# A change to a kernel

A Trainium2 kernel in raw Bass. Each change is traced through the code before it is run; then its result is given, and at the end why.

## The inputs

From the reference program:

~~~python
D_MODEL = 1024
BATCH = 1
SEQ = 512
DEPTH = 1
MIX_WIDTH = D_MODEL
GMLP_WIDTH = MIX_WIDTH // 2
RWKV_WIDTH = MIX_WIDTH - GMLP_WIDTH
HEAD_DIM = 64
GMLP_HEADS = GMLP_WIDTH // HEAD_DIM
RWKV_HEADS = RWKV_WIDTH // HEAD_DIM
CHUNK = 128
DECAY_LORA = 32
ICLR_LORA = 32
GATE_LORA = 96
RWKV_PROJ = 3 * RWKV_WIDTH + DECAY_LORA + ICLR_LORA + GATE_LORA
IN_WIDTH = 2 * GMLP_WIDTH + RWKV_PROJ
N_GROUPS = 4
EXPERTS_PER_GROUP = 8
N_EXPERTS = N_GROUPS * EXPERTS_PER_GROUP
TOP_K = 2
EXPERT_HIDDEN = 512
MOE_BLOCK = 128
RMS_EPS = 1e-6
LN_EPS = 1e-5
GN_EPS = 64e-5
DEPTH_2 = 2
PLE_DIM = 256
N_EVEN = (DEPTH_2 + 1) // 2
N_ODD = DEPTH_2 // 2
SSD_HEADS = 16
SSD_HEAD_DIM = 64
SSD_INNER = SSD_HEADS * SSD_HEAD_DIM
SSD_GROUPS = 2
SSD_HPG = SSD_HEADS // SSD_GROUPS
SSD_STATE = 128
SSD_CONV = 4
SSD_CHUNK = 128
SSD_XBC = SSD_INNER + 2 * SSD_GROUPS * SSD_STATE
SC_DIM = 1024
SC_CONV = 3
MIX_IN = SSD_INNER + SSD_XBC + SSD_HEADS + 3 * SC_DIM
MIX_OUT = SSD_INNER + SC_DIM
def setup_inputs(seed=0):
    out = dict(first_inputs(seed))
    for name, value in second_inputs(seed + 1).items():
        if name != "x":
            out[name + "_2"] = value
    return out
def setup_inputs(seed=0):
    import zlib
    import numpy as np
    out = dict(_drawn_inputs(seed))
    spreads = {}
    factors = {'ada_b': 4.974,
     'norm1_g': 3.462,
     'gmlp_ln_w': 7.621,
     'gmlp_ln_b': 29.05,
     'gmlp_bs': 3.46,
     'rwkv_w2': 6.962,
     'rwkv_a0': 2.727,
     'rwkv_k_k': 26.138,
     'rwkv_k_a': 5.449,
     'rwkv_gn_w': 27.071,
     'rwkv_gn_b': 46.335,
     'norm2_g': 3.524,
     'router_group_b': 8.0,
     'router_expert_b': 22.628,
     'ssd_conv_b_2': 8.0,
     'ssd_d_2': 4.399,
     'ssd_norm_w_2': 29.595,
     'b_qkv_2': 8.0,
     'attn_sinks_2': 8.0,
     'b_o_2': 5.052,
     'b_ple_gate_2': 8.0}
    for name, (base, spread) in spreads.items():
        noise = np.random.default_rng([zlib.crc32(name.encode()), seed]).standard_normal(out[name].shape)
        drawn = base * np.exp(spread * noise) if base else spread * noise
        out[name] = jnp.asarray(drawn.astype(out[name].dtype))
    for name, factor in factors.items():
        out[name] = (out[name] * factor).astype(out[name].dtype)
    return out
~~~

## The kernel

This version passes the check below. Parts that the changes do not touch are left out, as marked.

~~~python
from contextlib import ExitStack
import numpy as np
import concourse.bass as bass
from concourse import mybir
ALU = mybir.AluOpType
ACT = mybir.ActivationFunctionType
AX = mybir.AxisListType
F32 = mybir.dt.float32
I32 = mybir.dt.int32
F32R = mybir.dt.float32r
P = 128
SEQ = 512
D = 1024
KT = D // P
NCH = SEQ // P
HD = 64
LEVELS = 7
RAW = 4
RING = 8
UNIT = 2048
N_EXP = 32
# ... lines 22 to 29 left out
FT = FF // P
# ... lines 31 to 83 left out
def cols(lo, hi):
    return slice(lo, hi)
# ... lines 86 to 105 left out
def dense_plan():
# ... lines 107 to 109 left out
    def mat(group, key, layer, columns, k0=0, nk=KT):
        n = len(range(*columns.indices(1 << 20))) if isinstance(columns, slice) else len(columns)
        unit(group, nk, n, lambda a: rows(a[key][layer], k0, nk, columns))
# ... lines 113 to 116 left out
    for name, lo in (("zu", 0), ("r", 1024), ("k", 1536), ("v", 2048)):
# ... lines 118 to 123 left out
    for j in range(4):
        mat(("w_out", j), "w_out", 0, cols(256 * j, 256 * j + 256))
    n_first = len(plan)
# ... lines 127 to 137 stand in the diff
        mat(("mix_out", j), "w_out_mix_2", 0, cols(256 * j, 256 * j + 256), 8 * h)
    def ffn(layer):
# ... lines 140 to 160 left out
PLAN, N_FIRST = dense_plan()
MOE_UNITS = 6 * N_EXP
SPLIT_UNITS = [i for i, p in enumerate(PLAN) if p[0][0] not in ("ada",)]
SPLIT_NO = {i: n for n, i in enumerate(SPLIT_UNITS)}
# ... lines 165 to 167 left out
GROUPS = [g for g in dict.fromkeys(p[0] for p in PLAN) if g[0] not in ("ada", "zv")]
GROUPS = [("zv", 0), ("zv", 1)] + [q for g in GROUPS for q in ([(*g, h) for h in range(4)] if g[0] == "ple_w" else [g])]
GROUP_NO = {g: i for i, g in enumerate(GROUPS)}
def aux_plan():
# ... lines 172 to 191 left out
    a += [("ss", 2), ("sb", 2), ("lg",), ("lt",)] + [("ht", m, h) for m in range(4) for h in range(2)] + [("rank",), ("idx",)]
    a += [("comb", k) for k in range(4)]
    a += [("da_t",), ("last",)]
# ... lines 195 to 203 stand in the diff
            for i in range(N_ATT + 3):
                a += [("sc", i)] if i < N_ATT else []
                a += [("pt", i - 2)] if 2 <= i < N_ATT + 2 else []
                a += [("pv", i - 3)] if i >= 3 else []
        for which in ("mix", "ffn"):
            a += [("lnm", which, layer), ("lnv", which, layer), ("lnb", which, layer)]
    return a
AUX = aux_plan()
AUX_NO = {name: i for i, name in enumerate(AUX)}
# ... lines 213 to 216 left out
    for layer in range(2):
# ... lines 218 to 232 left out
        self.eng, self.sem, self.n = eng, sem, 0
# ... lines 234 to 239 left out
def build(nc, x_t, params, w_dense, p_t, w_moe, out_t, stop=None):
    ctx = ExitStack()
    with ctx:
        at_byte = [SBUF_AT]
        def sb(name, cols_):
            at = at_byte[0]
            at_byte[0] += -(-cols_ * 4 // 32) * 32
            return nc.alloc_sbuf_tensor_at(name, [P, cols_], F32, offset=at)
        sem = Named(nc, ctx)
# ... lines 249 to 252 left out
        reset = sb("reset", SEQ)
        mod = sb("mod", 48)
        gain = sb("gain", 64)
# ... lines 256 to 258 left out
        psD = ctx.enter_context(nc.psum_tensor("psD", [P, 2, 2, 512], F32))
        psA = ctx.enter_context(nc.psum_tensor("psA", [P, 4, 512], F32))
        ident, ones, blk = (masks[:, P * i:P * i + P] for i in range(3))
# ... lines 262 to 265 left out
        def pc(name, j=None, n=1):
            lo, w = PCOL[name]
            return par[:, lo:lo + w] if j is None else par[:, lo + j:lo + j + n]
        def flat(lo, n):
            return arena[:, lo:lo + n]
        def area(lo, tiles):
            return arena[:, lo:lo + tiles * SEQ].rearrange("p (k t) -> p k t", k=tiles)
        X, H, YC = area(0, 8), area(4096, 8), area(8192, 8)
# ... lines 274 to 285 left out
        stat = small[:, 0:4]
        AR = HF.rearrange("p (j c a t) -> p j c a t", j=4, c=4, a=2)
        def ring_of(u, nk, nco):
            lo = (u % RAW) * UNIT
            return ring[:, lo:lo + nk * nco].rearrange("p (k n) -> p k n", k=nk)
        def bank(name):
            return psA[:, AUX_NO[name] % 4, :]
        def dbank(group):
            return psD[:, GROUP_NO[group] % 2, :, :]
        def ready(eng, name):
            eng.wait_ge(sem("aux_ready"), AUX_NO[name] + 1)
        def freed(name):
            return sem(f"aux_free{AUX_NO[name] % 4}")
        def group_ready(eng, group):
            eng.wait_ge(sem("units_done"), last_unit(("zv",) if group[0] == "zv" else group) + 1)
        def group_freed(group):
            return sem(f"pair_free{GROUP_NO[group] % 2}")
# ... lines 303 to 322 left out
            def enter(self, group):
                self(last_unit(("zv",) if group[0] == "zv" else group) + 1)
            def leave(self, group):
                self(last_unit(("zv",) if group[0] == "zv" else group) + 2)
        def part_ready(eng, name, k):
            eng.wait_ge(sem("x_lo"), PART_NO[(name, k)] + 1)
# ... lines 329 to 351 left out
        MB = 8192
        HT = flat(MB, 4096).rearrange("p (m d) -> p m d", m=4)
        msmall = flat(MB + 4096, 2560)
        at = [0]
# ... lines 356 to 480 left out
        PRE2 = flat(MB + 22528, 512)
# ... lines 482 to 517 left out
        def moe_act(act, step, root, ahead, x_hi):
# ... lines 519 to 554 left out
            def body(E):
                first = E.e == 0
                last = E.e == N_EXP - 1
# ... lines 558 to 589 left out
            act.activation(YS[(N_EXP - 1) % 2], y_banks, ACT.Copy).then_inc(sem("y_copied"), 1)
# ... lines 591 to 593 left out
            with act.If(n_over > 0):
                with act.Fori(0, MAX_OVER) as b:
                    act.wait_ge(sem("o_xt"), b + 1)
                    act.activation(XO, x_banks, ACT.Copy).then_inc(sem("o_xe"), 1)
# ... lines 598 to 600 left out
                    act.activation(YS[0], y_banks, ACT.Copy).then_inc(sem("o_ys"), 1)
# ... lines 602 to 613 left out
                    root(small[:, P * (m - 1):P * m])
            root(small[:, P * 3:P * 4])
# ... lines 616 to 627 stand in the diff
            ready(dve, sb2)
            for k in range(KT):
                dve.scalar_tensor_tensor(H[:, k, :], X[:, k, :], gain[:, k:k + 1], bank(sb2),
# ... lines 631 to 660 left out
            dve.tensor_tensor(E2, M2, M1, ALU.subtract).then_inc(sem("logit_diff"), 1)
# ... lines 662 to 699 left out
            for h in range(2):
                hs_ = slice(4 * h, 4 * h + 4)
# ... lines 702 to 729 left out
            def body(E):
                first = E.e == 0
                last = E.e == N_EXP - 1
# ... lines 733 to 781 left out
            for k in range(KT + 1):
# ... lines 783 to 785 left out
                if k >= 1:
                    x_lo("x0", k - 1, X0_P, X[:, k - 1, :])
# ... lines 788 to 798 stand in the diff
            keep_clock(out, 5)
            rw = pc("router_w").rearrange("p (k e) -> p k e", k=KT)
# ... lines 801 to 825 left out
            def x_rows(count, buf, signal):
# ... lines 827 to 829 left out
                mm.then_inc(sem(signal), 1)
# ... lines 831 to 837 left out
            def down(tiles):
# ... lines 839 to 885 left out
            def body(E):
                first = E.e == 0
                last = E.e == N_EXP - 1
# ... lines 889 to 956 left out
        YS2, BC = area(4096, 16), area(12288, 4)
        XDT = flat(14336, 4096).rearrange("p (c n) -> p c n", c=4)
        HIN = [flat(18432 + 1024 * c, 1024) for c in range(3)]
        DT = [flat(21504 + 512 * i, 512) for i in range(8)]
        SELH = flat(21504, 2048).rearrange("p (h t) -> p h t", h=16)
        GB = [flat(25600 + 512 * i, 512) for i in range(4)]
# ... lines 963 to 972 stand in the diff
        Z_P = parts(18432, 27648, 8)
        YS_HI = [area_r(lo, n)[:, k, :] for lo, n in ((18432, 8), (22528, 6), (31744, 2)) for k in range(n)]
        YS_LO = area_r(4096, 16)
        X_P = parts(4096, 8192, 8)
# ... lines 977 to 979 left out
        SQ2K = area(26624, 8)
# ... lines 981 to 999 left out
        def ln_part(n):
            return BC[:, 0, :] if n == 0 else SQ2K[:, 7, :]
# ... lines 1002 to 1018 left out
        def second_act(act, step, root, ahead, x_hi):
            for j in range(8):
                g = ("sc_ch", j)
                ahead.enter(g)
                group_ready(act, g)
                if j >= 2:
# ... lines 1025 to 1030 stand in the diff
                    ahead.enter(g)
                    group_ready(act, g)
                dst = YS2[:, q, :] if q < 8 else BC[:, q - 8, :]
                act.activation(dst, dbank(g)[:, b, :], ACT.Identity, scale=pc("conv_w", 36 + q),
                               bias=pc("conv_b", q)).then_inc(sem("conv_a"), 1)
                act.wait_ge(sem("conv_b"), q + 1)
# ... lines 1037 to 1059 stand in the diff
                    act.activation(GB[h % 4], GB[h % 4], ACT.Exp).then_inc(sem("seg_exp"), 1)
                else:
                    act.activation(CE[h % 4], bank(n_), ACT.Exp)
                    for c in range(4):
                        cs = slice(P * c, P * c + P)
                        ins = act.activation(GB[h % 4][:, cs], bank(n_)[:, cs], ACT.Relu, bias=acst[:, c, h:h + 1],
                                             scale=-1.0)
                    ins.then_inc(freed(n_), 1)
                    act.wait_ge(freed(n_), AUX_NO[n_] // 4 + 1)
# ... lines 1069 to 1075 stand in the diff
                g = ("z", j // 2)
                if j % 2 == 0:
# ... lines 1078 to 1081 left out
                act.activation(ZT[j % 4], dbank(g)[:, j % 2, :], ACT.Silu).then_inc(sem("z_silu"), 1)
# ... lines 1083 to 1087 left out
            for j in range(8):
                act.wait_ge(sem("z_mul"), j + 1)
                act.activation(SQK[:, j, :], YS2[:, j, :], ACT.Square).then_inc(sem("y_sq"), 1)
# ... lines 1091 to 1097 left out
            def layer_norm(n, root_done=lambda: None, part_done=lambda k: None):
                for k in range(KT):
                    act.wait_ge(sem("ln_c"), KT * n + k + 1)
                    act.activation(SQ2K[:, k, :], X[:, k, :], ACT.Square).then_inc(sem("ln_sq"), 1)
                root(stat)
                root_done()
                which, layer = ("mix", "ffn")[n % 2], n // 2
# ... lines 1105 to 1112 left out
            for layer in range(2):
# ... lines 1114 to 1167 left out
                for j in range(FT):
# ... lines 1169 to 1173 left out
                    act.activation(SGT[j % 2], dbank(g)[:, 0, :], ACT.Silu).then_inc(sem("ffn_silu"), 1)
# ... lines 1175 to 1181 left out
                def ple_copy(h):
# ... lines 1183 to 1186 left out
                    ins.then_inc(group_freed(g), 1)
# ... lines 1188 to 1196 left out
                for j in range(4):
# ... lines 1198 to 1203 left out
                    ins.then_inc(group_freed(g), 1)
                    ahead.leave(g)
                    if layer == 0:
# ... lines 1207 to 1213 stand in the diff
                g = ("sc_ch", j)
                ahead.enter(g)
# ... lines 1216 to 1218 left out
                dve.tensor_tensor(pr, GB[j % 2], dbank(g)[:, 1, :], ALU.mult).then_inc(sem("sc_prod"), 1)
# ... lines 1220 to 1222 left out
                step(dve.tensor_scalar(y, pr, pc("sc_w", 16 + j), None, ALU.mult))
                for t in (1, 2):
# ... lines 1225 to 1230 stand in the diff
                    ahead.enter(g)
                    group_ready(dve, g)
                step(dve.tensor_tensor(YS2[:, 8 + j, :], YS2[:, 8 + j, :], dbank(g)[:, j % 2, :], ALU.mult))
# ... lines 1234 to 1239 stand in the diff
                if b == 0:
                    ahead.enter(g)
                dve.wait_ge(sem("conv_a"), q + 1)
                for t in (1, 2, 3):
                    step(dve.scalar_tensor_tensor(dst[:, t:SEQ], dbank(g)[:, b, 0:SEQ - t],
                                                  pc("conv_w", 12 * (3 - t) + q), dst[:, t:SEQ], ALU.mult, ALU.add))
                dve.nop().then_inc(sem("conv_b"), 1)
# ... lines 1247 to 1290 stand in the diff
                    ready(dve, n_)
                    take(n_, dve.tensor_tensor(
# ... lines 1293 to 1296 left out
            for g in range(2):
                n_ = ("cb", g)
                ready(dve, n_)
                take(n_, dve.tensor_tensor(CBM[g].rearrange("p (c t) -> p c t", c=4),
# ... lines 1301 to 1336 stand in the diff
                ins.then_inc(sem("seg"), 1)
            def head_end(h):
# ... lines 1339 to 1352 left out
            def ys_lo(j):
                part_hi_ready(dve, "ys", j)
                dve.tensor_tensor(YS_LO[:, j, :], YS2[:, j, :], YS_HI[j], ALU.subtract)\
                   .then_inc(sem("x_lo"), 1)
            for j in range(8):
# ... lines 1358 to 1363 left out
                dve.tensor_tensor(YS2[:, j, :], YS2[:, j, :], ZT[j % 4], ALU.mult).then_inc(sem("z_mul"), 1)
# ... lines 1365 to 1380 left out
            def layer_norm(n):
                which, layer = ("mix", "ffn")[n % 2], n // 2
                m_, v_, b_ = (((t, which, layer)) for t in ("lnm", "lnv", "lnb"))
                ready(dve, m_)
                for k in range(KT):
                    dve.scalar_tensor_tensor(X[:, k, :], bank(m_), -1.0 / D, X[:, k, :], ALU.mult, ALU.add)\
# ... lines 1387 to 1394 stand in the diff
                for k in range(KT + 1):
                    if k < KT:
                        dve.scalar_tensor_tensor(X[:, k, :], X[:, k, :], pc(f"ln_{which}_g", 8 * layer + k),
                                                 bank(b_), ALU.mult, ALU.mult).then_inc(sem("ln_s"), 1)
                    if k >= 1:
                        part_hi_ready(dve, (("gu", "ple")[n % 2], layer), k - 1)
                        dve.scalar_tensor_tensor(X_P[1][:, k - 1, :], X[:, k - 1, :],
                                                 pc(f"ln_{which}_b", 8 * layer + k - 1), X_P[0][:, k - 1, :],
                                                 ALU.add, ALU.subtract).then_inc(sem("x_lo"), 1)
# ... lines 1404 to 1406 left out
            def residual(groups, scale, signal, src=None):
                for j in range(8):
# ... lines 1409 to 1414 left out
                    dve.scalar_tensor_tensor(X[:, j, :], X[:, j, :], scale,
                                             dbank(g)[:, j % 2, :] if src is None else src[j % 2],
                                             ALU.mult, ALU.add).then_inc(sem(signal), 1)
                    counts[signal] += 1
                    dve.wait_ge(sem(signal), counts[signal])
                    if src is not None:
# ... lines 1421 to 1427 stand in the diff
                else:
                    attention(dve, step, take, done_with, ahead)
# ... lines 1430 to 1433 left out
                for half in range(2):
                    for j in GATE_TILES[half]:
# ... lines 1436 to 1444 left out
                        dve.tensor_tensor(HID_P[1][:, j % HS, :], TH[j % 2], HID_P[0][:, j % HS, :],
                                          ALU.subtract).then_inc(sem("x_lo"), 1)
# ... lines 1447 to 1456 left out
                for j in range(4):
                    g = ("ple_g", layer, j)
                    ahead.enter(g)
                    dve.wait_ge(group_freed(g), GROUP_NO[g] // 2 + 1)
# ... lines 1461 to 1475 left out
        def attention(dve, step, take, done_with, ahead):
# ... lines 1477 to 1514 left out
            def norm(i):
# ... lines 1516 to 1519 left out
                dve.wait_ge(freed(("sc", i)), AUX_NO[("sc", i)] // 4 + 1)
# ... lines 1521 to 1524 left out
            for i in range(N_ATT + 1):
                if i < N_ATT:
# ... lines 1527 to 1543 stand in the diff
                cs = slice(P * c, P * c + P)
                pe.transpose(out[:, 16 * c:16 * c + 16], DT[7][0:16, cs], ident[0:16, 0:16])
# ... lines 1546 to 1551 stand in the diff
                for g in range(2):
                    mm = pe.transpose(out[:, P * g:P * g + P], BC[:, g, P * c:P * c + P], ident)
# ... lines 1554 to 1564 left out
                    mm = pe.matmul(out[:, cs], BC[:, g, cs], BC[:, 2 + g, cs], start=True, stop=True)
                filled(mm)
# ... lines 1567 to 1577 stand in the diff
            spread(1)
            pe.wait_ge(sem("hin"), 1)
            for j in range(8):
# ... lines 1581 to 1587 stand in the diff
                    h = 2 * j + o_
                    for c in range(4):
                        cs = slice(P * c, P * c + P)
                        dst = out[HD * o_:HD * o_ + HD, cs]
                        mm = pe.matmul(dst, XDT[:, c, HD * h:HD * h + HD], GB[h % 4][:, cs], start=True, stop=(c == 0))
# ... lines 1593 to 1601 stand in the diff
            mix_out(0, 0, "ys")
            for g in range(2):
# ... lines 1604 to 1610 left out
            xr = tile_of(X_P)
# ... lines 1612 to 1627 left out
            def layer_norm(n):
                which, layer = ("mix", "ffn")[n % 2], n // 2
# ... lines 1630 to 1636 left out
                if which == "ffn":
                    ple(layer, 1)
# ... lines 1639 to 1645 stand in the diff
                    ple(layer, 2)
                    ple(layer, 3)
            for layer in range(2):
# ... lines 1649 to 1702 left out
                for half in range(2):
                    for j in GATE_TILES[half]:
                        dense(("gu", layer, j), xr, at=("gu", layer) if j == 0 else None)
                    for j in range(4):
                        dense(("down", layer, half, j),
                              lambda k: (HID_P[0][:, k % HS, :], HID_P[1][:, k % HS, :]),
                              at=("hid", layer) if j == 0 else None, order=lambda k, half=half: FT // 2 * half + k)
# ... lines 1710 to 1721 left out
        def _(sp_):
            sp_.dma_start(XF, x_t).then_inc(sem("x_in"), 16)
            sp_.dma_start(par[:, :], params).then_inc(sem("par_in"), 16)
            def load(i):
# ... lines 1726 to 1731 left out
                lo = (i % RAW) * UNIT
# ... lines 1733 to 1794 left out
        def _(act):
# ... lines 1796 to 1857 left out
            for g, w, i in LORAS:
                ahead.enter(g)
                group_ready(act, g)
                act.activation(LO[0:w, i, :], dbank(g)[0:w, 0, :], ACT.Identity,
                               scale=gain[0:w, 8 + n:9 + n]).then_inc(sem("shift_a"), 1)
# ... lines 1863 to 1933 left out
        def _(dve):
            step = Steps(dve, sem("dve_step"))
            asked = [0]
            def inv_sqrt(ins, ap):
# ... lines 1938 to 1945 left out
            def inverse(count, ap):
                dve.wait_ge(sem("root_out"), count)
                step(dve.reciprocal(ap, ap))
# ... lines 1949 to 1954 stand in the diff
                hi, lo_ = parts_of(u, nk, nco)
                dve.wait_ge(sem("w_hi"), n + 1)
                dve.tensor_tensor(lo_, ring_of(u, nk, nco), hi, ALU.subtract).then_inc(sem("w_lo"), 1)
            ahead = Ahead(cut)
            ahead.limit = last_unit(("lora_g",))
            def x_lo(name, k, both, src):
                part_hi_ready(dve, name, k)
                dve.tensor_tensor(both[1][:, k, :], src, both[0][:, k, :], ALU.subtract).then_inc(sem("x_lo"), 1)
            dve.wait_ge(sem("par_in"), 16)
            lo = PCOL["mu_r"][0]
# ... lines 1965 to 1968 left out
            take(("ss", 1), dve.tensor_scalar(small[:, :], bank(("ss", 1)), 1.0 / D, 1e-6, ALU.mult, ALU.add))
            inv_sqrt(dve.nop(), small[:, :])
            for k in range(KT):
                ins = dve.tensor_tensor(H[:, k, :], X[:, k, :], small[:, :], ALU.mult)
# ... lines 1973 to 1981 left out
            for h in range(2):
                ahead.enter(("zv", h))
                dve.wait_ge(group_freed(("zv", h)), GROUP_NO[("zv", h)] // 2 + 1)
# ... lines 1985 to 1995 left out
            for name, buf in (("r", R), ("k", K), ("v", V)):
                for h in range(2):
                    ahead.enter((name, h))
                    for b in range(2):
                        j = 2 * h + b
                        dve.wait_ge(sem("shift_a"), n + 1)
                        ins = dve.scalar_tensor_tensor(
# ... lines 2003 to 2088 left out
            for c in range(NCH):
# ... lines 2090 to 2111 left out
                for lv in range(LEVELS):
# ... lines 2113 to 2135 left out
                    if lv in (2, 4):
                        n_ = ("mo", c, lv // 2 - 1)
                        ready(dve, n_)
                        lo = 16 + 8 * c + 4 * (lv // 2 - 1)
# ... lines 2140 to 2183 left out
            for h in range(4):
                ahead.enter(("w_out", h))
                group_ready(dve, ("w_out", h))
                for b in range(2):
                    j = 2 * h + b
                    dve.scalar_tensor_tensor(X[:, j, :], dbank(("w_out", h))[:, b, :], mod[:, 16 + j:17 + j],
                                             X[:, j, :], ALU.mult, ALU.add).then_inc(sem("x_mixed"), 1)
                dve.wait_ge(sem("x_mixed"), 2 * h + 2)
                dve.nop().then_inc(group_freed(("w_out", h)), 1)
# ... lines 2193 to 2202 stand in the diff
            def aux(name):
                n = done_aux[0]
                assert AUX[n] == name, (AUX[n], name)
                done_aux[0] += 1
                if n >= 4:
                    pe.wait_ge(sem(f"aux_free{n % 4}"), n // 4)
                return psA[:, n % 4, :]
            def filled(mm):
                mm.then_inc(sem("aux_ready"), 1)
            def weights(u, nk, nco):
                pe.wait_ge(sem("w_lo"), SPLIT_NO[u] + 1)
                return parts_of(u, nk, nco)
            def product(out, w, x, start, stop_):
# ... lines 2216 to 2219 left out
            def keep_clock(bank_, n):
                for _ in range(n):
                    pe.matmul(bank_, ones, masks[:, 0:SEQ], start=True, stop=True)
            def dense(group, rhs, widths=(P, P), at=None, order=lambda k: k, part=None):
                n = GROUP_NO[group]
                if n >= 2 and part != 1:
                    pe.wait_ge(sem(f"pair_free{n % 2}"), n // 2)
                if part != 1:
                    keep_clock(psD[:, n % 2, 0, :], WARM.get(at, 0))
                units = UNITS_OF[group]
                k0, total = 0, sum(nk for _, nk, _ in units)
                for i, (u, nk, nco) in enumerate(units):
                    if part is not None and i != part:
                        k0 += nk
                        continue
                    w = weights(u, nk, nco)
                    offs = [sum(widths[:b]) for b in range(len(widths))]
                    def column(b, k):
                        off, width = offs[b], widths[b]
                        return product(psD[0:width, n % 2, b, :], [v[:, k, off:off + width] for v in w],
                                       rhs(order(k0 + k)), k0 + k == 0, k0 + k == total - 1)
                    if at is not None:
                        for k in range(nk):
                            part_ready(pe, at, order(k0 + k))
                            for b in range(len(widths)):
                                mm = column(b, k)
                    else:
                        for b in range(len(widths)):
                            for k in range(nk):
                                mm = column(b, k)
                    mm.then_inc(sem("units_done"), 1)
                    k0 += nk
            def tile_of(both):
                return lambda k: (both[0][:, k, :], both[1][:, k, :])
            def colsum(name, src, tiles, m=ones, ready_at=None):
                out = aux(name)
                for k in range(tiles):
                    if ready_at is not None:
# ... lines 2258 to 2268 stand in the diff
                for m in range(NCH):
                    mm = pe.matmul(out[:, P * m:P * m + P], stat[:, m:m + 1].to_broadcast([P, P]), ident,
                                   start=True, stop=True)
                filled(mm)
            def modulation(c, j, unit):
# ... lines 2274 to 2277 left out
                at = PCOL["c"][0]
# ... lines 2279 to 2283 left out
            def to_column(name, row, n, last):
                out = aux(name)
                pe.wait_ge(freed(last), AUX_NO[last] // 4 + 1)
# ... lines 2287 to 2336 left out
            for c in range(NCH):
# ... lines 2338 to 2399 left out
                pe.wait_ge(freed(("u0", c)), AUX_NO[("u0", c)] // 4 + 1)
# ... lines 2401 to 2405 left out
                pe.wait_ge(freed(("sa", c)), AUX_NO[("sa", c)] // 4 + 1)
# ... lines 2407 to 2421 left out
            for c in range(NCH):
                pe.wait_ge(freed(("y", c)), AUX_NO[("y", c)] // 4 + 1)
# ... lines 2424 to 2431 left out
                filled(mm)
            for h in range(4):
# ... lines 2434 to 2443 stand in the diff
    from concourse.bass_utils import run_bass_kernel_spmd
    a = {k: np.asarray(v) for k, v in inputs.items()}
    dense = np.zeros((len(PLAN) + 2, P, UNIT), np.float32)
# ... lines 2447 to 2464 left out
~~~

## The check

Each version is built for the chip and then run in the instruction-level simulator with its race detector on. The run must end, and the outputs must be finite and agree with the reference within bounds. A version can fail by a data race, a semaphore race, a deadlock, NaN or inf, wrong values, a read of memory that it has not written, or a refusal by the build. The simulator fills memory that was never written with NaN and refuses most reads of bytes that still belong to an earlier tile.

## Change 1, to the kernel above

~~~diff
--- before.py
+++ after.py
@@ -127,11 +127,11 @@
     for j in range(8):
         mat(("sc_ch", j), "w_in_mix_2", 0,
             np.r_[3600 + P * j:3728 + P * j, 4624 + P * j:4752 + P * j])
+    mat(("dt",), "w_in_mix_2", 0, cols(2560, 2576))
     for j in range(4):
         mat(("sc_b", j), "w_in_mix_2", 0, cols(2576 + 256 * j, 2832 + 256 * j))
     for j in range(6):
         mat(("xbc", j), "w_in_mix_2", 0, cols(1024 + 256 * j, 1280 + 256 * j))
-    mat(("dt",), "w_in_mix_2", 0, cols(2560, 2576))
     for j in range(4):
         mat(("z", j), "w_in_mix_2", 0, cols(256 * j, 256 * j + 256))
     for j, h in ((0, 1), (1, 1), (0, 0), (1, 0), (2, 1), (2, 0), (3, 1), (3, 0)):
@@ -195,9 +195,7 @@
     a += [("bct", c) for c in range(4)] + [("xst", c, h) for c in range(4) for h in range(2)]
     a += [("cb", g) for g in range(2)]
     a += [("stt", c, g) for c in range(3) for g in range(2)]
-    a += [("acs", 0), ("acs", 1)]
-    for j in range(8):
-        a += [("acs", h) for h in (2 * j + 2, 2 * j + 3) if h < 16] + [("yd", j)]
+    a += [("acs", h) for h in range(16)]
     a += [("gss", g) for g in range(2)]
     for layer in range(2):
         if layer == 1:
@@ -616,12 +614,13 @@
             for k in range(KT):
                 act.wait_ge(sem("x_final"), k + 1)
                 x_hi(X0_P[0][:, k, :], X[:, k, :])
-        def moe_vector(dve, step, take, inv_sqrt, ahead, x_lo):
+        def moe_vector(dve, step, take, inv_sqrt, ahead, x_lo, by_token):
             dve.nop().then_inc(sem("m_lo"), CUT0)
             dve.nop().then_inc(sem("moe_start"), 1)
             step(dve.scalar_tensor_tensor(gain[:, 0:8], mod[:, 32:40], 1.0, pc("norm2_g"), ALU.add, ALU.mult))
             ready(dve, ("ss", 2))
-            take(("ss", 2), dve.tensor_scalar(stat, bank(("ss", 2))[:, 0:4], 1.0 / D, 1e-6, ALU.mult, ALU.add))
+            by_token(("ss", 2), PRE2)
+            step(dve.tensor_scalar(stat, stat, 1.0 / D, 1e-6, ALU.mult, ALU.add))
             inv_sqrt(dve.nop(), stat)
             dve.nop().then_inc(sem("stat"), 1)
             sb2 = ("sb", 2)
@@ -788,11 +787,11 @@
             if stop == 2:
                 dve.wait_ge(sem("x_final"), KT)
                 dve.nop().then_inc(sem("result"), 1)
-        def moe_tensor(pe, aux, filled, dense, colsum, product, keep_clock, token_sums, spread):
+        def moe_tensor(pe, aux, filled, dense, colsum, product, keep_clock, spread):
             out = aux(("ss", 2))
             for k, src in enumerate([PRE2, YC[:, 6, :], YC[:, 7, :]]):
                 pe.wait_ge(sem("presum" if k == 0 else "sq2"), 1 if k == 0 else 6 + k)
-                mm = token_sums(out, src, k == 0, k == 2)
+                mm = pe.matmul(out, ones, src, start=(k == 0), stop=(k == 2))
             filled(mm)
             spread(("sb", 2), 1)
             out = aux(("lg",))
@@ -963,10 +962,11 @@
         CE = [flat(27648 + 512 * i, 512) for i in range(4)]
         CBM = [flat(29696 + 512 * g, 512) for g in range(2)]
         BTOK = flat(30720, 1024).rearrange("p (c g n) -> p c g n", c=4, g=2)
-        XDE = flat(31744, 1024)
+        XDE = [flat(lo, 1024) for lo in (31744, 23552)]
         ACST, DTT, DEC, DEE = (flat(32768 + 64 * i, 64) for i in range(4))
         acst, dtt, dee = (t.rearrange("p (c h) -> p c h", c=4) for t in (ACST, DTT, DEE))
         dec = DEC.rearrange("p (h c) -> p h c", h=16)
+        YD = [psD[:, GROUP_NO[("xbc", 5)] % 2, b, :] for b in range(2)]
         ZT = [GB[0], GB[1], GB[2], GB[3]]
         SQ = flat(14336, 4096)
         SQK = area(14336, 8)
@@ -1025,6 +1025,19 @@
                     act.wait_ge(sem("sc_prod"), j - 1)
                 act.activation(GB[j % 2], dbank(g)[:, 0, :], ACT.Copy).then_inc(sem("sc_c"), 1)
                 ahead.leave(g)
+            ahead.enter(("dt",))
+            group_ready(act, ("dt",))
+            ahead.leave(("dt",))
+            act.wait_ge(sem("dt_abs"), 1)
+            act.activation(DT[2][0:16], DT[1][0:16], ACT.Exp, scale=-1.0).then_inc(sem("dt_exp"), 1)
+            act.activation(gain[0:16, 56:57], pc("a_log")[0:16], ACT.Exp).then_inc(sem("dt_exp"), 1)
+            for j in range(4):
+                ahead.enter(("sc_b", j))
+                group_ready(act, ("sc_b", j))
+                ahead.leave(("sc_b", j))
+            act.wait_ge(sem("last_in"), 1)
+            act.activation(DEE, DEE, ACT.Exp).then_inc(sem("last_exp"), 1)
+            act.activation(DEC, DEC, ACT.Exp).then_inc(sem("last_exp"), 1)
             for q in range(12):
                 g, b = ("xbc", q // 2), q % 2
                 if b == 0:
@@ -1037,23 +1050,20 @@
                 act.activation(dst, dst, ACT.Silu).then_inc(sem("xbc_done"), 1)
                 if b == 1:
                     ahead.leave(g)
-            ahead.leave(("dt",))
-            act.wait_ge(sem("dt_abs"), 1)
-            act.activation(DT[2][0:16], DT[1][0:16], ACT.Exp, scale=-1.0).then_inc(sem("dt_exp"), 1)
-            act.activation(gain[0:16, 56:57], pc("a_log")[0:16], ACT.Exp).then_inc(sem("dt_exp"), 1)
             for c in range(4):
                 n_ = ("bct", c)
                 ready(act, n_)
                 act.activation(BTOK[:, c].rearrange("p g n -> p (g n)"), bank(n_)[:, 0:256], ACT.Copy)\
                    .then_inc(freed(n_), 1)
-            act.wait_ge(sem("last_in"), 1)
-            act.activation(DEE, DEE, ACT.Exp).then_inc(sem("last_exp"), 1)
-            act.activation(DEC, DEC, ACT.Exp).then_inc(sem("last_exp"), 1)
+            for g in range(2):
+                n_ = ("stt", 0, g)
+                ready(act, n_)
+                act.activation(HIN[0][:, 512 * g:512 * g + 512], bank(n_), ACT.Copy).then_inc(freed(n_), 1)
             for h in range(16):
                 n_ = ("acs", h)
                 ready(act, n_)
                 if h >= 4:
-                    ready(act, ("yd", h // 2 - 2))
+                    act.wait_ge(sem("yd"), h // 2 - 1)
                 if h % 2 == 0:
                     act.wait_ge(sem("seg"), h // 2 + 1)
                     act.activation(CE[h % 4], bank(n_), ACT.Exp).then_inc(freed(n_), 1)
@@ -1069,7 +1079,7 @@
                     act.activation(GB[h % 4], GB[h % 4], ACT.Exp, scale=-1.0).then_inc(sem("seg_exp"), 1)
                 if h == 13:
                     ahead.leave(("z", 0))
-            ready(act, ("yd", 7))
+            act.wait_ge(sem("yd"), 8)
             for k in range(KT):
                 x_hi(Z_P[0][:, k, :], X[:, k, :])
             for j in range(8):
@@ -1207,7 +1217,7 @@
                         for k in (2 * j, 2 * j + 1):
                             act.wait_ge(sem("x_mid"), k + 1)
                             x_hi(Q_P[0][:, k, :], X[:, k, :])
-        def second_vector(dve, step, take, inv_sqrt, ahead, x_lo):
+        def second_vector(dve, step, take, inv_sqrt, ahead, x_lo, by_token):
             def done_with(g):
                 dve.nop().then_inc(group_freed(g), 1)
             for j in range(8):
@@ -1225,6 +1235,48 @@
                     step(dve.scalar_tensor_tensor(y[:, t:SEQ], pr[:, 0:SEQ - t], pc("sc_w", 8 * (2 - t) + j),
                                                   y[:, t:SEQ], ALU.mult, ALU.add))
                 ahead.leave(g)
+            g = ("dt",)
+            ahead.enter(g)
+            group_ready(dve, g)
+            x, ab, u, s_, s2, q_ = (DT[i][0:16] for i in range(6))
+            step(dve.tensor_scalar(x, dbank(g)[0:16, 0, :], pc("dt_b")[0:16], None, ALU.add))
+            done_with(g)
+            ahead.leave(g)
+            dve.scalar_tensor_tensor(ab, x, -1.0, x, ALU.mult, ALU.max).then_inc(sem("dt_abs"), 1)
+            def softplus_start():
+                dve.wait_ge(sem("dt_exp"), 1)
+                step(dve.tensor_scalar(s_, u, 2.0, None, ALU.add))
+                step(dve.reciprocal(s_, s_))
+                step(dve.tensor_tensor(s_, s_, u, ALU.mult))
+                step(dve.tensor_tensor(s2, s_, s_, ALU.mult))
+                step(dve.tensor_scalar(q_, s2, 1.0 / 15, None, ALU.mult))
+                return x, s_, s2, q_
+            def softplus_end(x, s_, s2, q_):
+                for n in (13, 11, 9, 7, 5, 3):
+                    step(dve.scalar_tensor_tensor(q_, q_, 1.0 / n, s2, ALU.add, ALU.mult))
+                step(dve.scalar_tensor_tensor(q_, q_, 1.0, s_, ALU.add, ALU.mult))
+                step(dve.tensor_scalar(x, x, 0.0, None, ALU.max))
+                step(dve.scalar_tensor_tensor(q_, q_, 2.0, x, ALU.mult, ALU.add))
+                dve.wait_ge(sem("dt_exp"), 2)
+                da, acs = DT[6][0:16], DT[7][0:16]
+                step(dve.tensor_scalar(da, q_, gain[0:16, 56:57], -1.0, ALU.mult, ALU.mult))
+                step(dve.tensor_tensor_scan(acs, reset[0:16, :], da, 0.0, ALU.mult, ALU.add))
+                step(dve.tensor_copy(SELH[0:16], ident[0:16, 0:16].unsqueeze(2).to_broadcast([16, 16, P])))
+                last = acs.rearrange("h (c t) -> h c t", c=4)[:, :, P - 1]
+                dl = DT[6][0:16, 0:64].rearrange("p (h c) -> p h c", h=16)
+                step(dve.tensor_tensor(dl, ident[0:16, 0:16].unsqueeze(2).to_broadcast([16, 16, 4]),
+                                       last.unsqueeze(1).to_broadcast([16, 16, 4]), ALU.mult))
+                dve.nop().then_inc(sem("acs_ready"), 1)
+            def decays():
+                n_ = ("da_t",)
+                ready(dve, n_)
+                step(dve.tensor_copy(ACST, bank(n_)[:, 0:64]))
+                take(n_, dve.tensor_copy(DTT, bank(n_)[:, 64:128]))
+                n_ = ("last",)
+                ready(dve, n_)
+                step(dve.tensor_copy(DEC, bank(n_)[:, 0:64]))
+                take(n_, dve.tensor_tensor(dee, bank(n_)[:, 0:64].rearrange("p (h c) -> p c h", h=16), acst, ALU.subtract))
+                dve.nop().then_inc(sem("last_in"), 1)
             for j in range(8):
                 g = ("sc_b", j // 2)
                 if j % 2 == 0:
@@ -1234,6 +1286,11 @@
                 if j % 2 == 1:
                     done_with(g)
                     ahead.leave(g)
+                if j == 1:
+                    middle = softplus_start()
+                elif j == 3:
+                    softplus_end(*middle)
+            decays()
             for q in range(12):
                 g, b = ("xbc", q // 2), q % 2
                 dst = YS2[:, q, :] if q < 8 else BC[:, q - 8, :]
@@ -1247,44 +1304,6 @@
                 if b == 1:
                     done_with(g)
                     ahead.leave(g)
-            g = ("dt",)
-            ahead.enter(g)
-            group_ready(dve, g)
-            x, ab, u, s_, s2, q_ = (DT[i][0:16] for i in range(6))
-            step(dve.tensor_scalar(x, dbank(g)[0:16, 0, :], pc("dt_b")[0:16], None, ALU.add))
-            done_with(g)
-            ahead.leave(g)
-            dve.scalar_tensor_tensor(ab, x, -1.0, x, ALU.mult, ALU.max).then_inc(sem("dt_abs"), 1)
-            dve.wait_ge(sem("dt_exp"), 1)
-            step(dve.tensor_scalar(s_, u, 2.0, None, ALU.add))
-            step(dve.reciprocal(s_, s_))
-            step(dve.tensor_tensor(s_, s_, u, ALU.mult))
-            step(dve.tensor_tensor(s2, s_, s_, ALU.mult))
-            step(dve.tensor_scalar(q_, s2, 1.0 / 15, None, ALU.mult))
-            for n in (13, 11, 9, 7, 5, 3):
-                step(dve.scalar_tensor_tensor(q_, q_, 1.0 / n, s2, ALU.add, ALU.mult))
-            step(dve.scalar_tensor_tensor(q_, q_, 1.0, s_, ALU.add, ALU.mult))
-            step(dve.tensor_scalar(x, x, 0.0, None, ALU.max))
-            step(dve.scalar_tensor_tensor(q_, q_, 2.0, x, ALU.mult, ALU.add))
-            dve.wait_ge(sem("dt_exp"), 2)
-            da, acs = DT[6][0:16], DT[7][0:16]
-            step(dve.tensor_scalar(da, q_, gain[0:16, 56:57], -1.0, ALU.mult, ALU.mult))
-            step(dve.tensor_tensor_scan(acs, reset[0:16, :], da, 0.0, ALU.mult, ALU.add))
-            step(dve.tensor_copy(SELH[0:16], ident[0:16, 0:16].unsqueeze(2).to_broadcast([16, 16, P])))
-            last = acs.rearrange("h (c t) -> h c t", c=4)[:, :, P - 1]
-            dl = DT[6][0:16, 0:64].rearrange("p (h c) -> p h c", h=16)
-            step(dve.tensor_tensor(dl, ident[0:16, 0:16].unsqueeze(2).to_broadcast([16, 16, 4]),
-                                   last.unsqueeze(1).to_broadcast([16, 16, 4]), ALU.mult))
-            dve.nop().then_inc(sem("acs_ready"), 1)
-            n_ = ("da_t",)
-            ready(dve, n_)
-            step(dve.tensor_copy(ACST, bank(n_)[:, 0:64]))
-            take(n_, dve.tensor_copy(DTT, bank(n_)[:, 64:128]))
-            n_ = ("last",)
-            ready(dve, n_)
-            step(dve.tensor_copy(DEC, bank(n_)[:, 0:64]))
-            take(n_, dve.tensor_tensor(dee, bank(n_)[:, 0:64].rearrange("p (h c) -> p c h", h=16), acst, ALU.subtract))
-            dve.nop().then_inc(sem("last_in"), 1)
             for c in range(4):
                 for h in range(2):
                     n_ = ("xst", c, h)
@@ -1301,36 +1320,37 @@
                                            bank(n_).rearrange("p (c t) -> p c t", c=4),
                                            pair[:, 1, :].unsqueeze(1).to_broadcast([P, 4, P]), ALU.mult))
             dve.wait_ge(sem("last_exp"), 2)
+            def scaled_rows(c):
+                if c == 2:
+                    ready(dve, ("stt", 0, 1))
+                dve.tensor_tensor(XDE[c % 2].rearrange("p (h v) -> p h v", h=16),
+                                  XDT[:, c, :].rearrange("p (h v) -> p h v", h=16),
+                                  dee[:, c, :].unsqueeze(2).to_broadcast([P, 16, HD]), ALU.mult)\
+                   .then_inc(sem("xde"), 1)
             for c in range(3):
-                if c > 0:
-                    ready(dve, ("stt", c - 1, 1))
-                step(dve.tensor_tensor(XDE.rearrange("p (h v) -> p h v", h=16),
-                                       XDT[:, c, :].rearrange("p (h v) -> p h v", h=16),
-                                       dee[:, c, :].unsqueeze(2).to_broadcast([P, 16, HD]), ALU.mult))
-                dve.nop().then_inc(sem("xde"), 1)
+                scaled_rows(c)
+            for c in (1, 2):
                 for g in range(2):
                     n_ = ("stt", c, g)
                     hs_ = slice(512 * g, 512 * g + 512)
-                    if c > 0:
-                        step(dve.tensor_tensor(HIN[c][:, hs_].rearrange("p (h v) -> p h v", h=8),
-                                               HIN[c - 1][:, hs_].rearrange("p (h v) -> p h v", h=8),
-                                               dec[:, 8 * g:8 * g + 8, c:c + 1].to_broadcast([P, 8, HD]), ALU.mult))
-                        ready(dve, n_)
-                        take(n_, dve.tensor_tensor(HIN[c][:, hs_], HIN[c][:, hs_], bank(n_), ALU.add))
-                    else:
-                        ready(dve, n_)
-                        take(n_, dve.tensor_copy(HIN[c][:, hs_], bank(n_)))
+                    if c == 1:
+                        first = ("stt", 0, g)
+                        dve.wait_ge(freed(first), AUX_NO[first] // 4 + 1)
+                    step(dve.tensor_tensor(HIN[c][:, hs_].rearrange("p (h v) -> p h v", h=8),
+                                           HIN[c - 1][:, hs_].rearrange("p (h v) -> p h v", h=8),
+                                           dec[:, 8 * g:8 * g + 8, c:c + 1].to_broadcast([P, 8, HD]), ALU.mult))
+                    ready(dve, n_)
+                    take(n_, dve.tensor_tensor(HIN[c][:, hs_], HIN[c][:, hs_], bank(n_), ALU.add))
             dve.nop().then_inc(sem("hin"), 1)
             def head_out(j):
-                n_ = ("yd", j)
-                ready(dve, n_)
-                take(n_, dve.scalar_tensor_tensor(YS2[:, j, :], YS2[:, j, :], pc("d_skip", j), bank(n_),
-                                                  ALU.mult, ALU.add))
+                dve.wait_ge(sem("yd"), j + 1)
+                dve.scalar_tensor_tensor(YS2[:, j, :], YS2[:, j, :], pc("d_skip", j), YD[j % 2],
+                                         ALU.mult, ALU.add).then_inc(sem("yd_taken"), 1)
             def head_start(h):
                 n_ = ("acs", h)
                 ready(dve, n_)
                 if h >= 4:
-                    ready(dve, ("yd", h // 2 - 2))
+                    dve.wait_ge(sem("yd"), h // 2 - 1)
                 for c in range(4):
                     cs, at_s = slice(P * c, P * c + P), acst[:, c, h:h + 1]
                     ins = dve.tensor_scalar(GB[h % 4][:, cs], bank(n_)[:, cs], at_s, at_s, ALU.min, ALU.subtract)
@@ -1387,8 +1407,10 @@
                        .then_inc(sem("ln_c"), 1)
                 dve.wait_ge(sem("ln_c"), KT * (n + 1))
                 dve.nop().then_inc(freed(m_), 1)
+                ahead.leave(("down", layer, 1, 3) if which == "ffn" else (("mix_out", 3), ("wo", 3))[layer])
                 ready(dve, v_)
-                take(v_, dve.tensor_scalar(stat, bank(v_)[:, 0:4], 1.0 / D, 1e-5, ALU.mult, ALU.add))
+                by_token(v_, ln_part(n))
+                step(dve.tensor_scalar(stat, stat, 1.0 / D, 1e-5, ALU.mult, ALU.add))
                 inv_sqrt(dve.nop(), stat)
                 dve.nop().then_inc(sem("stat"), 1)
                 ready(dve, b_)
@@ -1421,7 +1443,8 @@
                         dve.nop().then_inc(sem("x_res1"), 1)
                     if j % 2 == 1:
                         done_with(g)
-                        ahead.leave(g)
+                        if signal == "x_half" or j < 7:
+                            ahead.leave(g)
             for layer in range(2):
                 if layer == 0:
                     residual([("mix_out", j) for j in range(4)], ALPHA, "x_res")
@@ -1527,17 +1550,13 @@
                     scores(i)
                 if i >= 1:
                     norm(i - 1)
-        def second_tensor(pe, aux, filled, dense, colsum, weights, product, tile_of, token_sums, spread_stat):
+        def second_tensor(pe, aux, filled, dense, colsum, weights, product, tile_of, spread_stat):
             xr = tile_of(X0_P)
             for j in range(8):
                 dense(("sc_ch", j), xr, at="x0" if j == 0 else None)
+            dense(("dt",), xr, (16,))
             for j in range(4):
                 dense(("sc_b", j), xr)
-            for j in range(6):
-                dense(("xbc", j), xr)
-            dense(("dt",), xr, (16,))
-            for j in range(2):
-                dense(("z", j), xr)
             pe.wait_ge(sem("acs_ready"), 1)
             out = aux(("da_t",))
             for c in range(4):
@@ -1546,6 +1565,9 @@
                 mm = pe.transpose(out[:, 64 + 16 * c:80 + 16 * c], DT[5][0:16, cs], ident[0:16, 0:16])
             filled(mm)
             filled(pe.matmul(aux(("last",))[:, 0:64], ones[0:16, :], DT[6][0:16, 0:64], start=True, stop=True))
+            for j in range(6):
+                dense(("xbc", j), xr)
+            dense(("z", 0), xr)
             pe.wait_ge(sem("xbc_done"), 12)
             for c in range(4):
                 out = aux(("bct", c))
@@ -1567,11 +1589,13 @@
             for c in range(4):
                 n_ = ("bct", c)
                 pe.wait_ge(freed(n_), AUX_NO[n_] // 4 + 1)
-            for c in range(3):
+            def chunk_states(c):
                 pe.wait_ge(sem("xde"), c + 1)
                 for g in range(2):
-                    filled(pe.matmul(aux(("stt", c, g)), BTOK[:, c, g, :], XDE[:, 512 * g:512 * g + 512],
+                    filled(pe.matmul(aux(("stt", c, g)), BTOK[:, c, g, :], XDE[c % 2][:, 512 * g:512 * g + 512],
                                      start=True, stop=True))
+            for c in range(3):
+                chunk_states(c)
             def spread(h):
                 filled(pe.matmul(aux(("acs", h)), SELH[0:16, h, :], DT[7][0:16, :], start=True, stop=True))
             spread(0)
@@ -1581,7 +1605,11 @@
                 for h in (2 * j + 2, 2 * j + 3):
                     if h < 16:
                         spread(h)
-                out = aux(("yd", j))
+                out = YD[j % 2]
+                if j == 0:
+                    pe.wait_ge(group_freed(("xbc", 5)), GROUP_NO[("xbc", 5)] // 2 + 1)
+                elif j >= 2:
+                    pe.wait_ge(sem("yd_taken"), j - 1)
                 pe.wait_ge(sem("head_ce"), 2 * j + 2)
                 pe.wait_ge(sem("head_g"), 2 * j + 2)
                 for o_ in range(2):
@@ -1593,9 +1621,10 @@
                         if c > 0:
                             mm = pe.matmul(dst, HIN[c - 1][:, HD * h:HD * h + HD], CE[h % 4][:, cs],
                                            start=False, stop=True)
-                filled(mm)
-            for j in range(2, 4):
-                dense(("z", j), tile_of(Z_P), at="z" if j == 2 else None)
+                mm.then_inc(sem("yd"), 1)
+            pe.wait_ge(sem("yd_taken"), 8)
+            for j in range(1, 4):
+                dense(("z", j), tile_of(Z_P), at="z" if j == 1 else None)
             def mix_out(j, part, at=None):
                 dense(("mix_out", j), lambda k: (YS_HI[k], YS_LO[:, k, :]), at=at, order=lambda k: (k + 8) % 16,
                       part=part)
@@ -1639,7 +1668,7 @@
                 out = aux(("lnv", which, layer))
                 for k in range(KT):
                     pe.wait_ge(sem("ln_sq"), KT * n + k + 1)
-                    mm = token_sums(out, SQ2K[:, k, :], k == 0, k == KT - 1)
+                    mm = pe.matmul(out, ones, SQ2K[:, k, :], start=(k == 0), stop=(k == KT - 1))
                 filled(mm)
                 spread_stat(("lnb", which, layer), n + 2)
                 if which == "ffn":
@@ -1949,6 +1978,11 @@
             def take(name, ins):
                 ins.then_inc(freed(name), 1)
                 dve.wait_ge(freed(name), AUX_NO[name] // 4 + 1)
+            def by_token(name, scratch):
+                on_diag = scratch.rearrange("p (m t) -> p m t", m=NCH)
+                take(name, dve.tensor_tensor(on_diag, bank(name).rearrange("p (m t) -> p m t", m=NCH),
+                                             ident.unsqueeze(1).to_broadcast([P, NCH, P]), ALU.mult))
+                step(dve.tensor_reduce(stat, on_diag, AX.X, ALU.add))
             def cut(n):
                 u = SPLIT_UNITS[n]
                 _, nk, nco, _ = PLAN[u]
@@ -2193,10 +2227,10 @@
             if stop == 1:
                 dve.nop().then_inc(sem("result"), 1)
                 return
-            moe_vector(dve, step, take, inv_sqrt, ahead, x_lo)
+            moe_vector(dve, step, take, inv_sqrt, ahead, x_lo, by_token)
             if stop == 2:
                 return
-            second_vector(dve, step, take, inv_sqrt, ahead, x_lo)
+            second_vector(dve, step, take, inv_sqrt, ahead, x_lo, by_token)
         @block.tensor
         def _(pe):
             done_aux = [0]
@@ -2258,11 +2292,6 @@
                         pe.wait_ge(sem(ready_at[0]), ready_at[1](k))
                     mm = pe.matmul(out, m, src(k), start=(k == 0), stop=(k == tiles - 1))
                 filled(mm)
-            def token_sums(out, src, start, stop_):
-                for m in range(NCH):
-                    mm = pe.matmul(out[:, m:m + 1], src[:, P * m:P * m + P], ones[:, 0:1], start=start and m == 0, stop=stop_,
-                                   skip_group_check=True)
-                return mm
             def spread(name, count):
                 out = aux(name)
                 pe.wait_ge(sem("stat"), count)
@@ -2434,10 +2463,10 @@
                 dense(("w_out", h), tile_of(YC_P), at="yc" if h == 0 else None)
             if stop == 1:
                 return
-            moe_tensor(pe, aux, filled, dense, colsum, product, keep_clock, token_sums, spread)
+            moe_tensor(pe, aux, filled, dense, colsum, product, keep_clock, spread)
             if stop == 2:
                 return
-            second_tensor(pe, aux, filled, dense, colsum, weights, product, tile_of, token_sums, spread)
+            second_tensor(pe, aux, filled, dense, colsum, weights, product, tile_of, spread)
 STOP = None
 def kernel(**inputs):
     from concourse import bacc
~~~

### Trace

1. Hunks in order.
- Plan: `("dt",)` moves from after `xbc` to before `sc_b`.
- AUX: the eight `("yd", j)` entries go; `("acs", 0..15)` become consecutive.
- `moe_vector`: `ss 2` uses `by_token(..., PRE2)`. `moe_tensor`: one ones-matmul, 512 columns, replaces `token_sums`.
- Buffers: `XDE` becomes two (31744, 23552); `YD` is the two psD banks of `xbc 5`.
- ACT: dt exponentials move before `xbc`, `last_exp` too; explicit `sc_b` cuts; ACT copies `stt 0` to `HIN[0]`; head waits become `yd`.
- DVE: softplus moves into the `sc_b` loop, `decays()` before `xbc`; states reordered; `head_out` uses `yd`/`yd_taken`; last `ahead.leave` of a residual moves into `layer_norm`.
- PE: dt, sc_b, da_t, last, xbc, z0, then tokens, heads, z1..z3. Layer-norm variance uses a ones-matmul. `by_token` is defined and passed; `token_sums` is removed.

2. Does PE still follow AUX and GROUPS? `aux` asserts `AUX[n] == name`. PE asks da_t, last, bct, xst, cb, stt, acs 0, 1, then 2j+2, 2j+3, then gss. That matches the list. Eight entries removed is a multiple of four, so later banks keep their numbers. With `sc_ch 0` = n: dt n+8, sc_b n+9..12, xbc n+13..18, z0 n+19, z1 n+20. Dense calls come in that order, so each `pair_free` wait is on the group two before.

3. Is `YD` free? It is the pair of n+18; z0 holds the other pair. At j=0 PE waits `group_freed(("xbc", 5))` at `GROUP_NO // 2 + 1`, which DVE raises through `done_with` after the convolution. ACT's read of that bank precedes `conv_a`, on which DVE waits. At j=2 PE waits `yd_taken >= 1`, at j=7 `>= 6`: each bank's earlier reading is over. PE writes one bank while DVE reads the other. z1 shares the pair and starts after `pe.wait_ge(sem("yd_taken"), 8)`, its `keep_clock` included.

4. Accumulation inside YD: for each (head, c), `start=True` covers the columns, and for c>0 the `start=False` matmul follows at once. The PSUM page of the Trainium skill says the flag clears bits of the bank and quadrants, not data, and the matmul then sets its own columns. Each pair completes before the next start, so sums hold.

5. `head_out` no longer waits for its own completion. Is the later `YS2[:, j]` multiply ordered? The Trainium skill warns that a same-engine read-after-write on VectorE needs a semaphore. For j=0,1: PE waited `yd_taken >= 2` at j=3, then raised `yd`; ACT waits `yd >= 8` before z_silu, and DVE's product takes `ZT` from ACT. For j=2..7, Silu needs z1 or later, behind `yd_taken >= 8`. Ordered, provided the left-out lines wait on z_silu as the increment implies.

6. Heads reuse `GB[h % 4]` and `CE[h % 4]`. h=4 waits `yd >= 1` (heads 0,1 done), h=14 waits `yd >= 6` (heads 10,11 done). Right on ACT and DVE. acs 4 needs bank of acs 0, freed by ACT at h=0 with no yd wait, so no cycle.

7. The dt chain: can it lock? DVE reads dt, `done_with`, raises `dt_abs`. ACT cuts through `leave(("dt",))`, then waits `dt_abs`, raises `dt_exp`. DVE takes sc_b j=0,1, then `softplus_start`; at j=3 `softplus_end` raises `acs_ready`. PE queues sc_b 0..3, then waits `acs_ready`, then da_t and last. DVE finishes j=7, then `decays`. ACT has finished all sc_b cuts before waiting `last_in`, so DVE's `w_hi` waits are met. No cycle.

8. Do the earlier DT writes strike X0_P while sc_b and xbc read it? In the passing order z0 and z1, queued behind dt, read X0_P while DT and SELH were written, so no overlap there. New is ACST..DEE, 32768 to 33024, written during xbc. The definition of X0_P is left out. YS2, BC, DT and GB (4096-14336, 21504-27648) are written while it is read; a 4096-wide part in the tail that starts at 28672 or lower ends by 32768. No printed line shows an overlap.

9. Is softplus data safe? SELH covers DT0..3 (21504-23552) after their last step. PE reads DT5, DT6, DT7 for da_t and last. `XDE[1]` is 23552-24576, DT4 and DT5; its first write follows `ready` of xst and cb, behind da_t on PE. DT7 at 25088 and SELH survive for the spreads.

10. Chunk states. `scaled_rows(0)`, `(1)` fill both buffers; c=2 refills `XDE[0]` after `ready(dve, ("stt", 0, 1))`, when both reads are done. stt 2 needs stt 0's banks, which ACT frees right after bct. DVE at c=1 waits `freed(("stt", 0, g))` before reading `HIN[0]`, and that increment rides on ACT's copy. DVE then takes stt 1, 2 and raises `hin`. ACT waits for seg only after the copies. Each bank's free count is raised by one engine at a time, as PE refills only after it.

11. z1 now reads Z_P, made after `yd >= 8`. `at="z"` moves to z1, and `part_ready` covers all eight tiles. ACT makes all hi tiles before its z loop. The DVE lo loop is left out; z2 already needed all eight earlier. Z1's weights are cut by `leave(("xbc", 5))`, z2's by `leave(("z", 0))` at h=13, when z0 is done.

12. `by_token`: a ones-matmul leaves each token sum on every partition; times `ident` keeps token 128m+p on partition p; `AX.X` reduce over t gives [P,4]. `take` waits, `step` waits. One PSUM input, 512 fp32, one bank. The scratch: PRE2 and `SQ2K[:, 7, :]` are operands of the very matmuls that `ready` covers; `BC[:, 0, :]` lies outside YS_LO, which ends at 12288. Later users of PRE2's bytes are in left-out lines.

13. Delayed `ahead.leave`: names for n=0..3 are mix_out 3, down 0 1 3, wo 3, down 1 1 3, equal to the skipped groups. `enter` had already asked for one unit fewer, so only the last unit is late. ACT's half of it came before a DVE that had not begun the norm, so waiting later adds no cycle. PE's work before lnm is partly left out.

14. Weighing: no fault follows from the printed lines. The riskiest new access is the unfenced `head_out` write into `YS2` and the psD reuse, closed by `pe.wait_ge(sem("yd_taken"), 8)` and the `j - 1` wait. Residual risk is in left-out placements (X0_P, later users of PRE2). The forecast is a pass.

Verdict before the run: it passes the check (chance of passing: 82 in 100).

### Result

The version passed the check. It also gave the right result on a Trainium2 chip.

## Why change 1 passed

A near version failed with a data race:

~~~text
PsumBankConflict: PSUM bank conflict (core 0): PE WRITE(psD) and the earlier DVE READ(psD) both use PSUM bank 0, partitions 0-31, and nothing orders them: the earlier instruction is DVE instruction #992 and engine PE is only synchronized with DVE instructions through #991.
[cut]
~~~

From that version to this one:

~~~diff
--- before.py
+++ after.py
@@ -1623,4 +1623,5 @@
                                            start=False, stop=True)
                 mm.then_inc(sem("yd"), 1)
+            pe.wait_ge(sem("yd_taken"), 8)
             for j in range(1, 4):
                 dense(("z", j), tile_of(Z_P), at="z" if j == 1 else None)
~~~

The easiest place to break is the second use of the psD pair. `YD` borrows the pair of `("xbc", 5)`, and `("z", 1)`, two groups later, owns the same pair.

The `pair_free` wait in `dense` cannot protect it. Its count for `("z", 1)` is met by `done_with` of `("xbc", 5)`, raised before any head wrote `YD`. The last head trip, j = 7, waits only for `yd_taken` at 6, so the readings of j = 6 and j = 7 are still open. `pe.wait_ge(sem("yd_taken"), 8)` closes both, because the increment rides on the reading instruction of `head_out`.

The near version lacks exactly this line. Its message names a PE write and DVE read #992 on psD bank 0, with PE ordered only through #991. The read is likely `head_out(6)`, the first unawaited one on an even `YD` bank, and the write likely the start of `("z", 1)`; the message names neither source line.

The deciding rule comes from the message and the PSUM page of the Trainium skill: two engines on one bank and quadrant must be ordered. That page gives it as a hardware error, so the near version would be at risk on a chip too (not run). In the earlier kernel `yd` results used `aux` banks with `freed` counts.

The trace in hindsight. The forecast was right. Step 3 decided it: after the j = 7 wait at 6, only the wait at 8 stands before `("z", 1)`. The near version's message confirms that this line is needed. The trace did not say why the `pair_free` wait falls short, though step 2's group numbers show it.

Step 8 rested on the left-out definition of `X0_P`, step 5 on left-out lines around `z_silu`, step 11 on the left-out low-part loop, step 12 on later users of `PRE2`, and step 13 on left-out PE work. The pass shows no fault there in the simulator, and the chip run gave the right result; neither shows the unseen lines.

To carry over. When a PSUM bank of a rotating pool is borrowed after its group was freed, check that the next owner waits for the borrower's last readings, since the pool's own free count was met before the borrowing began.
